# A change to a kernel

A Trainium2 kernel in raw Bass. Each change is traced through the code before it is run; then its result is given, and at the end why.

## The inputs

From the reference program:

~~~python
D_MODEL = 1024
BATCH = 1
SEQ = 1024
DEPTH = 1
N_MIXERS = 3
MEM_LEN = 256
EPS = 1e-6
A_HEADS = 4
A_DQK = D_MODEL // 8
A_DV = D_MODEL // A_HEADS
A_CHUNK = 64
A_CONV = 4
A_IN = 2 * A_HEADS * A_DQK + 2 * A_HEADS * A_DV + 2 * A_HEADS
B_HEADS = 4
B_DK = D_MODEL // 8
B_DV = D_MODEL // B_HEADS
B_RANK = 16
B_TAU = 16.0
B_CHUNK = 32
B_IN = 2 * B_HEADS * B_DK + 2 * B_HEADS * B_DV + B_RANK
C_GROUP = 16
C_GROUPS = D_MODEL // C_GROUP
C_STATE = 64
DT_MIN = 1e-3
DT_MAX = 1e-1
X_HEADS = 4
X_DH = D_MODEL // X_HEADS
D_FF = ((8 * D_MODEL + 3 * 256 - 1) // (3 * 256)) * 256
kernel_name = 'hybrid_mlstm_gla_s5_xattn_swiglu'
F32 = jnp.float32
~~~

The reference program's inputs, by name, type and shape:

~~~text
x: float32 [1, 1024, 1024]
mem: float32 [1, 256, 1024]
norm_mix: float32 [1, 1024]
norm_x: float32 [1, 1024]
norm_ffn: float32 [1, 1024]
norm_mem: float32 [1024]
norm_final: float32 [1024]
a_w_in: float32 [1, 1024, 3080]
a_conv_w: float32 [1, 4, 1024]
a_gate_b: float32 [1, 8]
a_norm: float32 [1, 1024]
a_w_out: float32 [1, 1024, 1024]
b_w_in: float32 [0, 1024, 3088]
b_gate_w2: float32 [0, 16, 512]
b_gate_b: float32 [0, 512]
b_norm: float32 [0, 1024]
b_w_out: float32 [0, 1024, 1024]
c_w_in: float32 [0, 1024, 1024]
c_lam_re: float32 [0, 64, 64]
c_lam_im: float32 [0, 64, 64]
c_log_dt: float32 [0, 64]
c_b_re: float32 [0, 64, 64, 16]
c_b_im: float32 [0, 64, 64, 16]
c_c_re: float32 [0, 64, 16, 64]
c_c_im: float32 [0, 64, 16, 64]
c_d: float32 [0, 1024]
c_w_gate: float32 [0, 1024, 1024]
c_b_gate: float32 [0, 1024]
c_w_out: float32 [0, 1024, 1024]
x_w_q: float32 [1, 1024, 1024]
x_w_kv: float32 [1, 1024, 2048]
x_w_o: float32 [1, 1024, 1024]
f_w_gate: float32 [1, 1024, 2816]
f_w_up: float32 [1, 1024, 2816]
f_w_down: float32 [1, 2816, 1024]
~~~

## The kernel

This version passes the check below. Parts that the changes do not touch are left out, as marked.

~~~python
import concourse.bass as bass
from concourse import mybir
from contextlib import ExitStack
F32, F32R = mybir.dt.float32, mybir.dt.float32r
ALU = mybir.AluOpType
ACT = mybir.ActivationFunctionType
AX = mybir.AxisListType.X
P = 128
EPS = 1e-6
LOWEST = -3.0e38
def build_block(nc, x, mem, norm_mix, norm_x, norm_ffn, norm_mem, norm_final, a_w_in, a_conv_w, a_gate_b,
                a_norm, a_w_out, x_w_q, x_w_kv, x_w_o, f_w_gate, f_w_up, f_w_down, out):
    S, D = x.shape[1], x.shape[2]
    M = mem.shape[1]
    KT = D // P
    TT = S // P
# ... lines 17 to 19 left out
    H = a_gate_b.shape[1] // 2
# ... lines 21 to 31 left out
    STRIPS = [("qk", 0), ("v", 0), ("o", 0)]
    for h in range(1, H):
        STRIPS += [("qk", h), ("v", h), ("o", h), ("wo", h - 1)]
    STRIPS += [("mk", j) for j in range(H)] + [("wo", H - 1)] + [("mv", j) for j in range(H)] + [("q", 0)]
# ... lines 36 to 43 left out
    AT = {s: n for n, s in enumerate(STRIPS)}
    assert NF % 2 == 0
    NGROUPS = {"qk": 4, "v": 4, "o": 4, "wo": 16, "mk": 1, "mv": 1, "q": 4, "xo": 16,
               "gate": 4, "up": 4, "down": 16, "last": 24}
    BY_ACT = {"v", "o", "mk", "mv", "q", "gate"}
    FIRST, FREED, took = {}, [], {"act": 0, "dve": 0, "up": 0}
    GROUPS = [(n, r) for n, (kind, _) in enumerate(STRIPS) for r in range(NGROUPS[kind])]
    at = GROUPS.index((NF, 0))
# ... lines 52 to 54 left out
        kind = STRIPS[n][0]
        if r == 0:
            FIRST[n] = GI[n, 0]
        who = "act" if kind in BY_ACT else "up" if kind == "up" else "dve"
        took[who] += 1
        FREED.append((who, took[who]))
# ... lines 61 to 67 stand in the diff
        DMAS.append((int(n in RAW2), dmas[n in RAW2]))
    PER_LOOP = {"strip": 6, "group": 48, "act": 8, "dve": 32, "up": 8}
    PARTS = {}
    def part(kind, h, r, what):
        PARTS.setdefault((AT[kind, h], r), []).append(what)
    for step, (kind, r) in enumerate([("v", 1), ("v", 2), ("v", 3), ("o", 0), ("o", 1), ("o", 3)]):
# ... lines 74 to 80 left out
    part("wo", H - 2, 3, ("memturn", 0, None))
    for p in range(3):
        part("wo", H - 2, 5 + 4 * p, ("scan", H - 1, p))
    for p in range(3, NP):
        part("mk", (p - 3) // 2, (0, "mid")[(p - 3) % 2], ("scan", H - 1, p))
# ... lines 86 to 100 left out
    part("wo", H - 1, 10, ("sumsq", 1, 0))
    part("wo", H - 1, 13, ("spread", 1, 0))
    part("wo", H - 1, 14, ("pieces", 2, (2,)))
    part("wo", H - 1, 15, ("pieces", 2, (3,)))
    part("mv", 0, "mid", ("pieces", 2, (4, 5, 6, 7)))
    part("mv", 0, "end", ("sumsq", 1, 1))
    part("mv", 1, "end", ("spread", 1, 1))
    part("mv", 2, "mid", ("pieces", 3, (2, 3, 4, 5)))
    part("mv", 3, "mid", ("pieces", 3, (6, 7)))
    part("mv", 3, "end", ("pieces", 2, LATE))
    part("mv", 3, "end", ("pieces", 3, LATE))
    part("xo", H - 1, 10, ("sumsq", 2, 0))
    part("xo", H - 1, 12, ("spread", 2, 0))
    for i in range(4):
        part("xo", H - 1, 12 + i, ("pieces", 4, (2 * i, 2 * i + 1)))
# ... lines 116 to 124 left out
    def run_parts(n, r, todo):
        for what, a, b in PARTS.get((n, r), []):
            todo[what](a, b)
# ... lines 128 to 130 left out
    def cols(w, at, width=SW):
# ... lines 132 to 135 left out
    with ctx:
        def sb(name, shape, dt=F32):
            return ctx.enter_context(nc.sbuf_tensor(name, shape, dt))
        def sem(name):
            return ctx.enter_context(nc.semaphore(name))
        NORM_X, NORM_F, A_NORM, NORM_M, CONV = 0, KT, 2 * KT, 3 * KT, 4 * KT
        NVEC = CONV + TAPS * KT
# ... lines 143 to 151 left out
        SG = sb("SG", [P, 2, S])
        YH = sb("YH", [P, 2, S], F32R)
        YL = sb("YL", [P, 2, S], F32R)
# ... lines 155 to 158 left out
        vcols = sb("vcols", [P, NVEC])
# ... lines 160 to 188 left out
        yf = sb("yf", [P, 2, P])
        ccol = sb("ccol", [P, 2, 6])
        acol8 = sb("acol8", [P, 2, 8])
        PS = ctx.enter_context(nc.psum_tensor("PS", [P, 8, HALF], F32))
        X0, X1, X2, X3 = (PS[:, NB + i, :] for i in range(4))
# ... lines 194 to 200 left out
        gain_out = SG[:, 0, :]
        tri = SG[:, 1, 0:P]
        cmax = SG[0:R, 1, HALF:HALF + 2 * (64 + P)].rearrange("r (a t) -> r a t", a=2)
# ... lines 204 to 209 left out
        QH = [VV[:, 1].rearrange("p t d -> p (t d)")[:, 0:2 * S].rearrange("p (a s) -> p a s", a=2), SG[:, :, :]]
# ... lines 211 to 213 left out
        sqb = [None, halves(SG[:, 1, :]), halves(QK[:, 0, 0, :])]
        xnf = [SG[:, 0, 0:HALF], SG[:, 0, HALF:], acc[:, 0, :], acc[:, 1, :]]
        xnf = [xnf, xnf, [flat(VV[:, 1])[:, i * HALF:(i + 1) * HALF] for i in range(4)]]
        rdiag = QK[:, 1, 0, 0:HALF].rearrange("p (t s) -> p t s", t=HALF // P)
        sqsum = [None, halves(QK[:, 1, 1, :]), SG[:, :, HALF:]]
        wgp = YH[:, 0, :].rearrange("p (k g) -> p k g", k=KT)
# ... lines 220 to 244 left out
        s_mm = sem("s_mm")
# ... lines 246 to 248 left out
        s_qk = sem("s_qk")
        s_gpe = sem("s_gpe")
        s_gd = sem("s_gd")
        s_ga = sem("s_ga")
# ... lines 253 to 258 stand in the diff
        s_xlp = sem("s_xlp")
        s_wdma2 = sem("s_wdma2")
        s_ex1 = sem("s_ex1")
        s_sg = sem("s_sg")
        s_sacc = sem("s_sacc")
        s_mu = sem("s_mu")
        s_st = sem("s_st")
# ... lines 266 to 278 left out
        s_tr = sem("s_tr")
        s_yf = sem("s_yf")
        s_yh = sem("s_yh")
        s_yl = sem("s_yl")
# ... lines 283 to 321 left out
        def strip_lo_ready(eng, n):
            eng.wait_ge(s_wlo, n + 1)
            if n in LO_SHARED:
                eng.wait_ge(s_wlod, LO_SHARED.index(n) + 1)
        def raw_of(n):
            return raw_v[RAW2[n]] if n in RAW2 else raw[:, :]
        def strip_src(kind, h):
            c3 = raw_of(AT[kind, h]).rearrange("p (k n) -> p k n", k=KT)
            r3 = raw_of(AT[kind, h]).rearrange("p (k n) -> p k n", k=2)
# ... lines 331 to 333 left out
            if kind in ("wo", "xo"):
                return [(r3, rows(a_w_out if kind == "wo" else x_w_o, h * SW))]
            w, at = {"v": (a_w_in, V0), "o": (a_w_in, O0), "mk": (x_w_kv, 0), "mv": (x_w_kv, D),
# ... lines 337 to 339 left out
        def _(sp):
            def load_strip(n):
                before = [m for m in range(n) if (m in RAW2) == (n in RAW2)]
                if before:
                    strip_lo_ready(sp, before[-1])
                if n == AT["mk", 1]:
                    sp.wait_ge(s_xs, MT)
                    sp.wait_ge(s_sq, TT + MT)
                if n == AT["mv", 0]:
                    sp.wait_ge(s_b, TT * H)
                for dst, src in strip_src(*STRIPS[n]):
                    sp.dma_start(dst, src).then_inc(s_wdma2 if n in RAW2 else s_wdma, 16)
            for t in range(TT):
                if t >= 4:
# ... lines 354 to 366 stand in the diff
                if n == AT["wo", H - 2]:
                    sp.wait_ge(s_b, TT * (H - 1))
                    sp.dma_start(gain_mem, norm_mem.rearrange("(o d) -> o d", o=1).to_broadcast([P, D])).then_inc(s_gain, 16)
                    for t in range(MT):
                        sp.dma_start(mxin[:, t, :], mem_t[t]).then_inc(s_min[t], 16)
                load_strip(n)
# ... lines 373 to 400 left out
        def _(pool):
            gp = nc.gpsimd
            gp.memset(ident[:, :], 0.0).then_inc(s_const, 1)
            gp.memset(ones[:, :], 1.0).then_inc(s_const, 1)
            gp.memset(tri, 1.0).then_inc(s_const, 1)
            gp.memset(causal[:, :], -LOWEST).then_inc(s_const, 1)
            gp.memset(half_neg[:, :], -0.5).then_inc(s_const, 1)
            gp.memset(YH[:, 0, :].bitcast(F32), 0.0).then_inc(s_const, 1)
            gp.memset(cmax, LOWEST).then_inc(s_const, 1)
            pool.wait_ge(s_const, 7)
            gp.affine_select(out=ident[:, :], in_=ident[:, :], compare_op=ALU.not_equal, fill=1.0, base=0,
                             pattern=[[-1, P]], channel_multiplier=1).then_inc(s_const, 1)
            gp.affine_select(out=causal[:, :], in_=causal[:, :], compare_op=ALU.is_ge, fill=0.0, base=0,
                             pattern=[[1, P]], channel_multiplier=-1).then_inc(s_const, 1)
            gp.affine_select(out=tri, in_=tri, compare_op=ALU.is_ge, fill=0.0, base=0,
                             pattern=[[1, P]], channel_multiplier=-1).then_inc(s_const, 1)
            def rms(t, count):
                pool.wait_ge(s_sq, TT + count)
                gp.tensor_scalar(stat[:, t, 1:2], stat[:, t, 0:1], 1.0 / D, EPS, ALU.mult, ALU.add).then_inc(s_ms, 1)
                pool.wait_ge(s_ms, count)
                gp.tensor_tensor(stat[:, t, 2:3], stat[:, t, 1:2], half_neg[:, 0:1], ALU.pow).then_inc(s_rs, 1)
            def split_lo_half(n, u):
                pool.wait_ge(s_whi, n + 1)
                at = slice(u * KT * P, (u + 1) * KT * P)
# ... lines 425 to 436 stand in the diff
                    pool.wait_ge(s_hsq, e + 1)
                    gp.tensor_scalar(cc[:, 3:4], cc[:, 2:3], 1.0 / DV, EPS, ALU.mult, ALU.add).then_inc(s_hm, 1)
                    pool.wait_ge(s_hm, e + 1)
# ... lines 440 to 451 stand in the diff
            def sumsq(which, half):
                c = 2 * which + half
                if which:
                    pool.wait_ge(s_ns, c - 1)
                else:
                    pool.wait_ge(s_sq, NT * (half + 1))
                gp.tensor_scalar(nmean[:, half, :], nsum[:, half, :], 1.0 / D, EPS, ALU.mult, ALU.add).then_inc(s_nm, 1)
                pool.wait_ge(s_nm, c + 1)
                if which:
                    pool.wait_ge(s_rd, c - 1)
                gp.tensor_tensor(nrms[:, half, :], nmean[:, half, :], half_neg[:, :], ALU.pow).then_inc(s_nr, 1)
            def pieces(c, ks):
                for k in ks:
                    if LO[c, k][0] == "pool":
                        hi, lo, full = norm_in(c, k)
                        pool.wait_ge(s_xh, PAT[c, k] + 1)
                        gp.tensor_tensor(lo, full, hi.bitcast(F32), ALU.subtract).then_inc(s_xlp, 1)
# ... lines 469 to 478 stand in the diff
                kind, h = STRIPS[n]
                for r in range(NGROUPS[kind]):
                    run_parts(n, r, todo)
                    if r < 2:
                        split_lo_half(n + 1, r)
                    if NGROUPS[kind] == 1:
                        run_parts(n, "mid", todo)
                        if n + 1 not in LO_SHARED:
                            split_lo_half(n + 1, 1)
                run_parts(n, "end", todo)
            def ffn_lo(j, i=None, rs=range(4)):
                k = 0 if i is None else i
                for r in rs:
                    c = 4 * j + r
                    pool.wait_ge(s_yh, Y_FFN + c + 1 + 8 * k)
                    nt, at = r % 2, (r // 2) * HALF
                    gp.tensor_tensor(YL[:, nt, at:at + HALF], acc[:, r % 2, :],
                                     YH[:, nt, at:at + HALF].bitcast(F32), ALU.subtract).then_inc(s_yl, 1)
            split_lo(NF + 1)
            sumsq(2, 1)
            ffn_lo(0, rs=(0,))
            pieces(5, (0, 1))
            ffn_lo(0, rs=(1,))
            pieces(5, range(2, KT))
# ... lines 503 to 514 left out
        def _(act):
            sc = nc.scalar
            def split_hi(n, i=None):
                k = 0 if i is None else i
                act.wait_ge((s_wdma, s_wdma2)[DMAS[n][0]], 16 * DMAS[n][1] + 16 * PER_LOOP["strip"] * k)
                if n >= 2:
                    act.wait_ge(s_mm, used(n - 2) + PER_LOOP["group"] * k)
                sc.activation(WH[:, n % 2, :], raw_of(n), ACT.Copy).then_inc(s_whi, 1)
            def square_tile(t, src, junk_out, count, dst=None):
                if count > 1:
                    act.wait_ge(s_sq, count - 1)
                sc.activation(junk_out, src, ACT.Square, accum_out=stat[:, t, 0:1] if dst is None else dst).then_inc(s_sq, 1)
            def gates(step, b):
                if step == 1:
                    act.wait_ge(s_gd, 1)
                    sc.activation(gt1[:, :], gt2[:, :], ACT.Exp).then_inc(s_ga, 1)
                    act.wait_ge(s_ga, 1)
                    sc.activation(gt2[:, :], gt1[:, :], ACT.Ln, bias=1.0).then_inc(s_ga, 1)
                if step == 4:
                    act.wait_ge(s_gd, 5)
                    sc.activation(decay[:, :], gt1[:, :], ACT.Exp).then_inc(s_ga, 1)
                    sc.activation(wa[:, :], gt2[:, :], ACT.Exp).then_inc(s_ga, 1)
                if step == 5:
# ... lines 538 to 543 stand in the diff
                        act.wait_ge(s_ga, 5)
                        act.wait_ge(s_gd, 6)
                    act.wait_ge(s_mu, e + 1)
                    if e >= 1:
# ... lines 548 to 550 left out
                    sc.activation(wT[:, :], X0[:, 0:P], ACT.Exp, scale=-1.0, bias=acol[:, e:e + 1]).then_inc(s_wt, 1)
                    sc.activation(wi[:, :], X0[:, 0:P], ACT.Exp, scale=-1.0, bias=mprev[:, e:e + 1]).then_inc(s_wi, 1)
                    sc.activation(ks[:, :], X0[:, P:2 * P], ACT.Copy, scale=wa[:, e:e + 1]).then_inc(s_ks, 1)
                if 1 <= p <= TT:
                    e = h * TT + p - 1
                    act.wait_ge(s_hs, e + 1)
                    if e >= 1:
                        act.wait_ge(s_hsq, e)
# ... lines 559 to 571 stand in the diff
                    if t == 0:
                        act.wait_ge(s_b, TT * (H - 1))
                    square_tile(t, mxin[:, t, :], mjunk, TT + t + 1)
            def memturn(a, b):
                act.wait_ge(s_mm, used(AT["o", H - 1]))
                for t in range(MT):
                    act.wait_ge(s_turn, TT + t + 1)
                    for q in range(2):
                        sc.activation(MH[:, 4 * q:4 * q + 4, t * P:(t + 1) * P],
                                      PS[:, NB + 2 * t + q, :].rearrange("p (k s) -> p k s", k=4),
                                      ACT.Copy).then_inc(s_mh, 1)
            def square(n, r):
                which, half, k = ("wo", "xo").index(STRIPS[n][0]) + 1, r // KT, r % KT
                adds = (KT - 1) * (2 * (which - 1) + half)
                act.wait_ge(s_fd, FREED[FIRST[n] + r][1])
                if r == 0 and which == 1:
                    act.wait_ge(s_yf, H * TT)
# ... lines 589 to 594 left out
                sc.activation(sqb[which][:, k % 2, :] if k else sqsum[which][:, half, :],
                              xT[:, k, half * HALF:(half + 1) * HALF], ACT.Square).then_inc(s_sqn, 1)
            def pieces(c, ks):
                for k in ks:
                    if c == 2 and k == EARLY[0]:
                        act.wait_ge(s_mm, used(AT["o", H - 1]))
                    if c == 2 and k == LATE[0]:
                        act.wait_ge(s_mm, used(AT["mv", H - 1]))
                    if c == 4 and k == 0:
                        act.wait_ge(s_mm, used(AT["q", H - 1]))
                    act.wait_ge(s_xnf, PAT[c, k] + 1)
                    hi, lo, full = norm_in(c, k)
                    sc.activation(hi, full, ACT.Copy).then_inc(s_xh, 1)
            def attn(h, p):
                if p < 4:
# ... lines 610 to 613 left out
                    for j in range(2):
                        sc.activation(ptok[:, e % 2, j * M:(j + 1) * M], PS[:, NB + e % 2, j * M:(j + 1) * M], ACT.Exp,
                                      scale=XSCALE, bias=acol8[:, e % 2, 2 + j:3 + j],
                                      accum_out=acol8[:, e % 2, 4 + j:5 + j]).then_inc(s_ex, 1)
                if p in (3, 5):
                    for dt in range(2):
                        c = 4 * h + 2 * (p // 2 - 1) + dt
                        act.wait_ge(s_pv, c + 1)
                        if dt == 0:
                            n = AT["wo", H - 1] if h == 0 else AT["xo", h - 1]
                            act.wait_ge(s_mm, FIRST[n] + KT if p == 3 else used(n))
                        at = (p // 2 - 1) * HALF
                        sc.activation(YH[:, dt, at:at + HALF], (X3, X0)[dt], ACT.Copy).then_inc(s_yh, 1)
            todo = {"gates": gates, "scan": scan, "memnorm": memnorm, "memturn": memturn,
                    "sumsq": lambda a, b: None, "spread": lambda a, b: None, "pieces": pieces, "attn": attn}
            def evac(n, r):
# ... lines 630 to 632 left out
                if kind == "qk":
# ... lines 634 to 638 left out
                    sc.activation(QK[:, h % 2, r % 2, at:at + HALF], acc[:, r % 2, :], ACT.Tanh, scale=0.5).then_inc(s_ex1, 1)
# ... lines 640 to 642 left out
                act.wait_ge(s_mm, g + 1)
                if kind == "v":
                    if r == 0 and h >= 2:
                        act.wait_ge(s_b, TT * (h - 1))
                    sc.activation(VV[:, h % 2, 2 * r:2 * r + 2, 0:DV], bank.rearrange("p (t d) -> p t d", t=2),
                                  ACT.Copy).then_inc(s_fa, 1)
                elif kind == "o":
                    if r == 0 and h == 0:
                        act.wait_ge(s_gd, 5)
                    if r == 0 and h >= 1:
                        act.wait_ge(s_yf, TT * h)
                    sc.activation(SG[:, r % 2, (r // 2) * HALF:(r // 2 + 1) * HALF], bank,
                                  ACT.Tanh, scale=0.5).then_inc(s_fa, 1)
                elif kind == "mk":
# ... lines 657 to 659 left out
                    sc.activation(KM[:, 2 * h:2 * h + 2, :], bank.rearrange("p (t d) -> p t d", t=2),
                                  ACT.Copy).then_inc(s_fa, 1)
                elif kind == "mv":
                    sc.activation(VM[:, :, h * SW:(h + 1) * SW], bank.rearrange("p (t d) -> p t d", t=2),
                                  ACT.Copy).then_inc(s_fa, 1)
                elif kind == "q":
# ... lines 666 to 671 left out
                    sc.activation(QH[h % 2][:, r % 2, (r // 2) * HALF:(r // 2 + 1) * HALF], bank,
                                  ACT.Copy).then_inc(s_fa, 1)
            def square_x(t):
                act.wait_ge(s_xin[t % 4], 16 * (t // 4 + 1))
                square_tile(t, xin[t % 4], junk, t + 1, nsum[:, t // NT, t % NT:t % NT + 1])
            def half_tile(t):
                act.wait_ge(s_turn, t + 1)
                dst, src = tile_of(t, 0, 4)
# ... lines 680 to 688 stand in the diff
                    square_x(4 + k // 2)
                    half_tile(4 + k // 2)
                if k in (4, 5):
                    square_x(2 + k)
# ... lines 693 to 695 left out
            pieces(1, range(KT))
            for n in range(NF):
                kind, h = STRIPS[n]
                for r in range(NGROUPS[kind]):
                    run_parts(n, r, todo)
                    if r == 0:
                        split_hi(n + 1)
                    if NGROUPS[kind] == 1:
                        run_parts(n, "mid", todo)
# ... lines 705 to 708 left out
                    elif (kind, h) == ("wo", H - 1) or (kind, h) == ("xo", H - 1) and r < KT:
# ... lines 710 to 712 left out
                run_parts(n, "end", todo)
            def silu_first(r):
                g = GI[NF, r]
                act.wait_ge(s_mm, g + 1)
                if r == 2:
                    act.wait_ge(s_ssq, 4)
                sc.activation(SG[:, r % 2, (r // 2) * HALF:(r // 2 + 1) * HALF], PS[:, g % NB, :], ACT.Silu).then_inc(s_fa, 1)
            def gate_evac(n, j, i):
                for r in range(4):
                    g = FIRST[n] + r
                    act.wait_ge(s_mm, g + 1 + PER_LOOP["group"] * i)
                    if r == 0:
                        act.wait_ge(s_hf, 4 * j + 8 * i)
                    sc.activation(SG[:, r % 2, (r // 2) * HALF:(r // 2 + 1) * HALF], PS[:, g % NB, :],
                                  ACT.Silu).then_inc(s_fa, 1)
            def ffn_hi(j, down, i=None, rs=range(4)):
                k = 0 if i is None else i
                for r in rs:
                    act.wait_ge(s_hf, 4 * j + r + 1 + 8 * k)
                    if r == 0:
                        act.wait_ge(s_mm, used(down) + PER_LOOP["group"] * k)
                    nt, at = r % 2, (r // 2) * HALF
                    sc.activation(YH[:, nt, at:at + HALF], acc[:, r % 2, :], ACT.Copy).then_inc(s_yh, 1)
            for r in range(KT, 2 * KT):
                square(NF - 1, r)
                if r == KT + 2:
                    split_hi(NF + 1)
# ... lines 740 to 742 left out
            pieces(5, (0, 1))
            ffn_hi(0, NF - 1, rs=(1,))
            pieces(5, range(2, KT))
            silu_first(2)
            silu_first(3)
            split_hi(NF + 2)
            ffn_hi(0, NF - 1, rs=(2, 3))
            with act.Fori(0, NJ // 2) as i:
                for u in range(2):
                    n = NF + 2 + 3 * u
                    split_hi(n + 1, i)
                    gate_evac(n, 1 + u, i)
                    split_hi(n + 2, i)
                    split_hi(n + 3, i)
# ... lines 757 to 761 left out
        def _(dve):
# ... lines 763 to 768 left out
            def gates(step, b):
# ... lines 770 to 772 left out
                if step == 1:
# ... lines 774 to 783 left out
                    v.scalar_tensor_tensor(out=gt2[:, :], in0=lf[:, :], scalar=-1.0, in1=lf[:, :], op0=ALU.mult,
# ... lines 785 to 787 left out
                    v.tensor_tensor(lf[:, :], lf[:, :], gt2[:, :], ALU.subtract).then_inc(s_gd, 1)
                if step == 2:
                    dve.wait_ge(s_gpe, 3)
                    v.tensor_copy(bcum[:, :], X1[:, 0:R])
                    link(v.tensor_copy(gtot[:, :], X1[:, R:2 * R]))
                    v.tensor_tensor(acol[:, :], ig[:, :], bcum[:, :], ALU.subtract).then_inc(s_gd, 1)
                if step == 3:
# ... lines 795 to 800 left out
                    v.tensor_scalar(gt1[0:R, :], ident[0:R, 0:R], cmax[:, a, 64 + P - 1:64 + P], None,
                                    ALU.mult).then_inc(s_gd, 1)
                if step == 4:
# ... lines 804 to 811 left out
                    v.tensor_tensor(gt1[:, :], mprev[:, :], mulast[:, :], ALU.subtract)
                    link(v.tensor_tensor(gt2[:, :], acol[:, :], mulast[:, :], ALU.subtract))
                    link(v.tensor_tensor(ig[0:R, :], mprev[0:R, :], ident[0:R, 0:R], ALU.mult))
# ... lines 815 to 818 left out
                    dve.wait_ge(s_gpe, 6)
                    v.tensor_tensor(mulast[:, :], bcum[:, :], X3[:, R:2 * R], ALU.add).then_inc(s_gd, 1)
            def scan(h, p):
                if 2 <= p <= TT + 1:
# ... lines 823 to 828 stand in the diff
                    v.tensor_tensor(wT[:, :], wT[:, :], causal[:, :], ALU.min).then_inc(s_mask, 1)
                    dve.wait_ge(s_st, e + 1)
                    dve.wait_ge(s_mask, e + 1)
                    if e >= 1:
                        dve.wait_ge(s_b, e)
                    v.scalar_tensor_tensor(out=wT[:, :], in0=X1[:, 2 * P:3 * P], scalar=QSCALE, in1=wT[:, :], op0=ALU.mult,
                                           op1=ALU.mult).then_inc(s_pt, 1)
# ... lines 836 to 838 left out
                    v.scalar_tensor_tensor(out=qs[:, :], in0=QK[:, h % 2, 0, p * P:(p + 1) * P], scalar=QSCALE,
                                           in1=wi[:, :], op0=ALU.mult, op1=ALU.mult).then_inc(s_qs, 1)
                if 1 <= p <= TT:
# ... lines 842 to 846 left out
                    elif c < TT - 1:
                        dve.wait_ge(s_cst, h * (TT - 1) + c)
                        v.scalar_tensor_tensor(out=Cst[:, :], in0=Cst[:, :], scalar=decay[:, e:e + 1],
                                               in1=X3[:, 0:DV + 1], op0=ALU.mult, op1=ALU.add).then_inc(s_cst, 1)
                    link(v.tensor_scalar(cc[:, 0:1], X2[:, DV:DV + 1], -1.0, emm[:, e:e + 1], ALU.mult, ALU.max))
                    link(v.tensor_tensor(cc[:, 1:2], X2[:, DV:DV + 1], cc[:, 0:1], ALU.max))
                    link(v.reciprocal(cc[:, 5:6], cc[:, 1:2]))
# ... lines 854 to 871 stand in the diff
                dve.wait_ge(s_ex1, c + 1)
                v.scalar_tensor_tensor(out=dst, in0=dst, scalar=1.0, in1=acc[:, r % 2, :], op0=ALU.add,
                                       op1=ALU.mult).then_inc(s_qk, 1)
            def finish_o(n, r):
                dst = SG[:, r % 2, (r // 2) * HALF:(r // 2 + 1) * HALF]
                dve.wait_ge(s_fa, FREED[FIRST[n] + r][1])
                v.tensor_scalar(dst, dst, 0.5, 0.5, ALU.mult, ALU.add).then_inc(s_sg, 1)
            def memnorm(a, b):
                dve.wait_ge(s_gain, 16)
                for t in range(MT):
                    dve.wait_ge(s_rs, t + 1)
                    v.scalar_tensor_tensor(out=mxs[:, t, :], in0=mxin[:, t, :], scalar=stat[:, t, 2:3], in1=gain_mem,
                                           op0=ALU.mult, op1=ALU.mult).then_inc(s_xs, 1)
            def memturn(a, b):
                for t in range(MT):
                    for q in range(2):
                        dve.wait_ge(s_mh, 2 * t + q + 1)
                        at = slice(t * P, (t + 1) * P)
                        v.tensor_tensor(ML[:, 4 * q:4 * q + 4, at], PS[:, NB + 2 * t + q, :].rearrange("p (k s) -> p k s", k=4),
                                        MH[:, 4 * q:4 * q + 4, at].bitcast(F32), ALU.subtract).then_inc(s_ml, 1)
# ... lines 892 to 898 left out
            def sumsq(which, half):
                c = 2 * which + half
                dve.wait_ge(s_ssq, c - 1)
                dve.wait_ge(s_nm, c - 1)
                v.tensor_copy(nsum[:, half, :], X2[:, 0:NT]).then_inc(s_ns, 1)
            def spread(which, half):
# ... lines 905 to 910 left out
                v.tensor_tensor(rdiag, ident[:, :].rearrange("p (o s) -> p o s", o=1).to_broadcast([P, NT, P]),
                                nrms[:, half, :].rearrange("p (t o) -> p t o", o=1).to_broadcast([P, NT, P]),
                                ALU.mult).then_inc(s_rd, 1)
            waiting = []
            def make_lo():
# ... lines 916 to 918 left out
                v.tensor_tensor(lo, full, hi.bitcast(F32), ALU.subtract).then_inc(s_xl, 1)
            def pieces(c, ks):
                for k in ks:
                    i = PAT[c, k]
                    if k == (EARLY if c in (2, 3) else range(KT))[0]:
                        dve.wait_ge(s_rt, c + 1)
                        if c == 1:
                            dve.wait_ge(s_xta, 4)
                    if i >= 4:
                        lo_ready(dve, *PIECES[i - 4])
                    hi, lo, full = norm_in(c, k)
                    gain = (NORM_M, NORM_X, NORM_F)[c // 2] + k
                    v.scalar_tensor_tensor(out=full, in0=xT[:, k, (c % 2) * HALF:(c % 2 + 1) * HALF],
                                           scalar=vcols[:, gain:gain + 1], in1=PS[:, BC[c], :], op0=ALU.mult,
                                           op1=ALU.mult).then_inc(s_xnf, 1)
                    if waiting:
                        make_lo()
                    if LO[c, k][0] == "dve":
                        waiting.append((c, k))
                    if (c, k) in ((0, KT - 1), (1, KT - 1), (3, LATE[1])) and waiting:
                        make_lo()
            def attn(h, p):
                if 1 <= p <= 4:
# ... lines 942 to 944 left out
                    for j in range(2):
                        last = v.tensor_scalar(ptok[:, e % 2, j * M:(j + 1) * M], ptok[:, e % 2, j * M:(j + 1) * M],
                                               acol8[:, e % 2, 6 + j:7 + j], None, ALU.mult)
                    last.then_inc(s_pn, 1)
                if p < 4:
# ... lines 950 to 952 left out
                    v.tensor_scalar(acol8[:, e % 2, 2:4], acol8[:, e % 2, 0:2], -XSCALE, None, ALU.mult).then_inc(s_mx, 1)
# ... lines 954 to 961 left out
                if p in (3, 5):
                    for dt in range(2):
                        c = 4 * h + 2 * (p // 2 - 1) + dt
                        dve.wait_ge(s_yh, H * TT + c + 1)
                        at = (p // 2 - 1) * HALF
                        v.tensor_tensor(YL[:, dt, at:at + HALF], (X3, X0)[dt], YH[:, dt, at:at + HALF].bitcast(F32),
                                        ALU.subtract).then_inc(s_yl, 1)
            todo = {"gates": gates, "scan": scan, "memnorm": memnorm, "memturn": memturn,
                    "sumsq": sumsq, "spread": spread, "pieces": pieces, "attn": attn}
            def add_residual(g, r, k=0):
                dve.wait_ge(s_mm, g + 1 + PER_LOOP["group"] * k)
                xt = xT[:, r % KT, (r // KT) * HALF:(r // KT + 1) * HALF]
                v.tensor_tensor(xt, PS[:, g % NB, :], xt, ALU.add).then_inc(s_fd, 1)
            def evac(n, r):
                kind, h = STRIPS[n]
                g = FIRST[n] + r
                if kind == "qk":
                    c, a, half = 4 * h + r, acc[:, r % 2, :], r // 2
                    bank = PS[:, g % NB, :]
                    tap = lambda j: vcols[:, CONV + KT * j + (r % 2) * H + h:CONV + KT * j + (r % 2) * H + h + 1]
                    dve.wait_ge(s_mm, g + 1)
                    if c >= 2:
                        dve.wait_ge(s_qk, c - 1)
                    link(v.tensor_scalar(a, bank, tap(TAPS - 1), None, ALU.mult))
                    for j in range(TAPS - 2, -1, -1):
                        lag = TAPS - 1 - j
                        ins = v.scalar_tensor_tensor(out=a[:, lag:], in0=bank[:, 0:HALF - lag], scalar=tap(j),
                                                     in1=a[:, lag:], op0=ALU.mult, op1=ALU.add)
                        if half:
                            link(ins)
                            ins = v.scalar_tensor_tensor(out=a[:, 0:lag], in0=halo[:, r % 2, TAPS - 1 - lag:], scalar=tap(j),
                                                         in1=a[:, 0:lag], op0=ALU.mult, op1=ALU.add)
# ... lines 994 to 1000 left out
                elif kind == "v" and r == 0:
                    finish_qk(h, 3)
                elif kind == "o" and r == 3:
                    for q in range(4):
                        finish_o(n, q)
                elif kind not in BY_ACT:
# ... lines 1007 to 1014 left out
            v.tensor_copy(vcols[:, :], PS[:, 2, 0:NVEC]).then_inc(s_vc, 1)
            dve.wait_ge(s_vc, 1)
            spread(0, 0)
            for k in range(KT):
                pieces(0, (k,))
# ... lines 1020 to 1028 left out
            v.tensor_tensor(wgp[:, :, 2 * H:4 * H], wg_raw, wgp[:, :, 0:2 * H].bitcast(F32), ALU.subtract).then_inc(s_wgs, 1)
            pieces(1, range(KT))
# ... lines 1031 to 1034 left out
                v.memset(VV[:, par, :, DV:DV + 1], 1.0).then_inc(s_ones, 1)
            for n in range(NF):
                kind, h = STRIPS[n]
                with_squares = kind in ("wo", "xo") and h == H - 1
# ... lines 1039 to 1049 stand in the diff
                        add_squares(which, (r - 1) // KT, (r - 1) % KT)
                if with_squares and which == 1:
                    add_squares(1, 1, KT - 1)
                run_parts(n, "end", todo)
            def up_evac(n, j, i=None, rs=range(4)):
                k = 0 if i is None else i
                for r in rs:
                    g = GI[n, r]
                    dve.wait_ge(s_mm, g + 1 + PER_LOOP["group"] * k)
                    dve.wait_ge(s_fa, FREED[GI[AT["gate", j], r]][1] + PER_LOOP["act"] * k)
                    if j >= 1 or r >= 2:
                        dve.wait_ge(s_yl, Y_FFN + 4 * j + r - 1 + 8 * k)
                    ins = v.tensor_tensor(acc[:, r % 2, :], PS[:, g % NB, :],
                                          SG[:, r % 2, (r // 2) * HALF:(r // 2 + 1) * HALF], ALU.mult)
# ... lines 1064 to 1069 left out
            sumsq(2, 1)
            spread(2, 1)
            up_evac(NF + 1, 0, rs=(0,))
            pieces(5, (0, 1))
            up_evac(NF + 1, 0, rs=(1,))
            pieces(5, range(2, KT))
# ... lines 1076 to 1081 left out
            def finish_out(t):
# ... lines 1083 to 1085 left out
                v.scalar_tensor_tensor(out=fout[t % 4], in0=out_banks(t), scalar=stat[:, t, 2:3], in1=gain_out,
                                       op0=ALU.mult, op1=ALU.mult).then_inc(s_xs, 1)
            n = len(STRIPS) - 1
            dve.wait_ge(s_gain, 32)
            for r in range(24):
                ft, at, width = last_tile(r)
                dve.wait_ge(s_mm, FIRST[n] + r + 1)
# ... lines 1093 to 1099 left out
        def _(pe):
            mm = nc.tensor.matmul
            def wait_strip(n, k=0):
                pe.wait_ge(s_whi, n + 1 + PER_LOOP["strip"] * k)
                if n in LO_SHARED:
                    strip_lo_ready(pe, n)
                else:
                    pe.wait_ge(s_wlo, n + 1 + PER_LOOP["strip"] * k)
# ... lines 1108 to 1124 left out
            def rowt(n, kk, ft):
                at = kk * D + ft * P
# ... lines 1127 to 1131 left out
            def group(n, r, k=0, before=None, mid=None):
# ... lines 1133 to 1136 left out
                if kind in ("wo", "xo", "down"):
                    at = (r // KT) * HALF
                    last = product(bank, [(rowt(n, kk, r % KT), (YH[:, kk, at:at + HALF], YL[:, kk, at:at + HALF]))
                                          for kk in range(2)])
                elif kind == "v":
                    for t in range(2):
                        at = (2 * r + t) * P
                        last = product(bank[:, t * DV:(t + 1) * DV], [(xpart(kk, at, P), col(n, kk, 0, SW)) for kk in range(KT)])
                elif kind == "mv":
                    for t in range(2):
                        if t:
                            mid()
                        last = product(bank[:, t * DV:(t + 1) * DV], [(mpart(kk, t * P, P), col(n, kk, 0, SW)) for kk in range(KT)])
                elif kind == "mk":
                    for t in range(2):
                        if t:
                            mid()
                        last = product(bank[:, t * M:(t + 1) * M], [(col(n, kk, t), mpart(kk, 0, M)) for kk in range(KT)])
                else:
                    at = (r // 2) * HALF
                    order = range(KT) if before is None else EARLY + LATE
                    last = product(bank, [(col(n, kk, r % 2), xpart(kk, at, HALF)) for kk in order], before)
                last.then_inc(s_mm, 1)
            def two_groups(n, half, c, between=None):
                for r in (2 * half, 2 * half + 1):
                    wait_bank(GI[n, r])
                for kk in range(KT):
                    if between is not None:
                        between(kk)
                    lo_ready(pe, c, kk)
                    xh, xl = xpart(kk, half * HALF, HALF)
                    for r in (2 * half, 2 * half + 1):
                        bank = PS[:, GI[n, r] % NB, :]
                        wh, wl = col(n, kk, r % 2)
                        mm(bank, wh, xh, start=(kk == 0), stop=False)
                        mm(bank, wh, xl, start=False, stop=False)
                        last = mm(bank, wl, xh, start=False, stop=(kk == KT - 1))
                        if kk == KT - 1:
                            last.then_inc(s_mm, 1)
            def gates(step, b):
                if step == 0:
                    pe.wait_ge(s_wgs, 1)
                    for half in range(NHALF):
                        for kk in range(KT):
# ... lines 1181 to 1190 left out
                if step == 2:
                    pe.wait_ge(s_gd, 2)
                    mm(X1[:, 0:R], tri, lf[:, :], start=True, stop=True)
                    mm(X1[:, R:2 * R], ones[:, :], lf[:, :], start=True, stop=True).then_inc(s_gpe, 1)
# ... lines 1195 to 1203 left out
            def scan(h, p):
                if p >= 3:
# ... lines 1206 to 1208 left out
                    if e >= 1:
                        pe.wait_ge(s_yf, e)
                    for kk in range(2):
                        last = nc.tensor.transpose(X1[:, kk * P:(kk + 1) * P], hs[:, e % 2, kk * P:(kk + 1) * P], ident[:, :])
                    last.then_inc(s_tr, 1)
                if p < TT:
# ... lines 1215 to 1220 left out
                    if p == 0:
                        pe.wait_ge(s_qk, 4 * (h + 1))
                        if h >= 1:
                            pe.wait_ge(s_yf, h * TT)
# ... lines 1225 to 1229 left out
                    mm(X1[:, 2 * P:3 * P], k_t, QK[:, h % 2, 0, at], start=True, stop=True).then_inc(s_st, 1)
                if 1 <= p <= TT:
# ... lines 1232 to 1239 left out
                    if c == 0:
                        pe.wait_ge(s_fa, FREED[FIRST[AT["v", h]] + 3][1])
# ... lines 1242 to 1249 left out
            def memturn(a, b):
                for t in range(MT):
                    pe.wait_ge(s_xs, t + 1)
                    if t == 0:
                        pe.wait_ge(s_yf, TT * (H - 1))
# ... lines 1255 to 1258 left out
            def sumsq(which, half):
                c = 2 * which + half
                pe.wait_ge(s_sacc, (KT - 1) * (c - 1))
                if c == 2:
                    pe.wait_ge(s_yf, H * TT)
                else:
                    pe.wait_ge(s_ns, c - 2)
                if c == 4:
                    pe.wait_ge(s_pa, 4 * H)
                for t in range(NT):
                    last = mm(X2[:, t:t + 1], sqsum[which][:, half, t * P:(t + 1) * P], ones[:, 0:1], start=True, stop=True)
                last.then_inc(s_ssq, 1)
            def spread(which, half):
# ... lines 1272 to 1278 left out
                if c == 4:
                    pe.wait_ge(s_yl, H * TT + 4 * H)
                mm(PS[:, BC[c], :], ones[:, :], rdiag.rearrange("p t s -> p (t s)"), start=True, stop=True).then_inc(s_rt, 1)
            def attn(h, p):
                if p < 4:
# ... lines 1284 to 1288 left out
                    if p == 0 and h:
                        pe.wait_ge(s_yl, H * TT + 4 * h)
                    if p == 0:
                        pe.wait_ge(s_fa, FREED[FIRST[AT["q", h]] + 3][1])
                    for j in range(2):
                        at = slice((2 * p + j) * P, (2 * p + j + 1) * P)
                        for kk in range(2):
                            last = mm(PS[:, NB + e % 2, j * M:(j + 1) * M], QH[h % 2][:, kk, at], KM[:, 2 * h + kk, :],
                                      start=(kk == 0), stop=(kk == 1))
# ... lines 1298 to 1308 left out
                if p in (3, 5):
                    half = p // 2 - 1
                    pe.wait_ge(s_pa, 4 * h + 2 * half + 2)
                    for dt in range(2):
                        c = 4 * h + 2 * half + dt
                        if c == 0:
                            pe.wait_ge(s_yf, H * TT)
                        if c >= 2:
                            pe.wait_ge(s_yl, H * TT + c - 1)
# ... lines 1318 to 1323 left out
            todo = {"gates": gates, "scan": scan, "memnorm": lambda a, b: None, "memturn": memturn, "sumsq": sumsq,
                    "spread": spread, "pieces": lambda a, b: None, "attn": attn}
# ... lines 1326 to 1338 left out
            pe.wait_ge(s_vec, 80)
            nc.tensor.transpose(PS[:, 2, 0:NVEC], vrows, ident[0:NVEC, 0:NVEC]).then_inc(s_vturn, 1)
            spread(0, 0)
            turn_x(4)
# ... lines 1343 to 1354 stand in the diff
                kind, h = STRIPS[n]
                for r in range(NGROUPS[kind]):
                    if n == 0:
                        continue
                    run_parts(n, r, todo)
                    if r == 0:
                        wait_strip(n)
                        if kind == "mk" and h == 0:
                            pe.wait_ge(s_ml, 2 * MT)
                    if kind == "wo" and r in (0, KT):
                        pe.wait_ge(s_yl, TT * h + TT // 2 * (r // KT + 1))
                    if kind == "xo" and r in (0, KT):
                        pe.wait_ge(s_yl, H * TT + 4 * h + 2 * (r // KT + 1))
                    if kind == "q" and h == 0 and r % 2 == 0:
                        group(n, r, before=2 + r // 2)
                    else:
                        group(n, r, mid=lambda: run_parts(n, "mid", todo))
                run_parts(n, "end", todo)
            def ffn_strip(n, i=None, lo=None):
                k = 0 if i is None else i
                wait_strip(n, k)
                if lo is not None:
                    pe.wait_ge(s_yl, lo + 8 * k)
                for r in range(NGROUPS[STRIPS[n][0]]):
# ... lines 1379 to 1381 left out
            sumsq(2, 1)
# ... lines 1383 to 1405 left out
            for r in range(24):
                if r in (0, KT):
                    pe.wait_ge(s_yl, Y_FFN + 4 * NJ - (0 if r else 2))
# ... lines 1409 to 1412 left out
                product(PS[:, (FIRST[n] + r) % NB, 0:width],
                        [(rowt(n, kk, ft), (YH[:, kk, at:at + width], YL[:, kk, at:at + width])) for kk in range(2)]).then_inc(s_mm, 1)
# ... lines 1415 to 1433 left out
~~~

## The check

Each version is built for the chip and then run in the instruction-level simulator with its race detector on. The run must end, and the outputs must be finite and agree with the reference within bounds. A version can fail by a data race, a semaphore race, a deadlock, NaN or inf, wrong values, a read of memory that it has not written, or a refusal by the build. The simulator fills memory that was never written with NaN and refuses most reads of bytes that still belong to an earlier tile. The race detector takes semaphore waits and drains, with what follows from them, as order. Queue order serves between TensorE's matmuls and transposes, except in the row-tile case below; on another engine it does not order a compute instruction's write after an earlier compute instruction's read, whatever the distance. It also counts as data races, when nothing orders them, two engines on one PSUM bank and 32-partition quadrant, reads included; two matmuls from different row tiles of one tiling mode into one bank and quadrant; and two Pool instructions in which different Q7 cores both read or both write the same 16 partitions, the cores being counted from each operand's start partition. A wait on an engine's compute instruction covers its earlier compute instructions. Most reads of SBUF or PSUM bytes last written under another tensor's name are refused, padding included.

## Change 1, to the kernel above

~~~diff
--- before.py
+++ after.py
@@ -61,7 +61,7 @@
     used = lambda n: GI[n, NGROUPS[STRIPS[n][0]] - 1] + 1
     NB = 4
     RAW2 = {AT["mk", 1]: 0, AT["mk", 3]: 0, AT["mv", 0]: 1, AT["mv", 2]: 1, AT["q", 0]: 1}
-    LO_SHARED = [AT["mv", 1], AT["mv", 2], AT["mv", 3], AT["q", 0]]
+    LO_SHARED = [AT["mk", 1], AT["mk", 2], AT["mk", 3], AT["wo", H - 1], AT["mv", 1], AT["mv", 2], AT["mv", 3], AT["q", 0]]
     DMAS, dmas = [], [0, 0]
     for n, (kind, _) in enumerate(STRIPS):
         dmas[n in RAW2] += 2 if kind == "qk" else 1
@@ -253,6 +253,7 @@
         s_ones = sem("s_ones")
         s_gr = sem("s_gr")
         s_xta = sem("s_xta")
+        s_wl0 = sem("s_wl0")
         s_wlod = sem("s_wlod")
         s_mh = sem("s_mh")
         s_ml = sem("s_ml")
@@ -354,13 +355,12 @@
                     sp.wait_ge(s_turn, t - 3)
                     sp.wait_ge(s_sq, t - 3)
                 sp.dma_start(xin[t % 4], x_t[t]).then_inc(s_xin[t % 4], 16)
-                if t == 1:
-                    load_strip(0)
                 if t == 3:
                     for v, at, n in ((norm_x, NORM_X, KT), (norm_ffn, NORM_F, KT), (a_norm, A_NORM, KT), (norm_mix, NORM_M, KT)):
                         sp.dma_start(vrows[at:at + n, :], v[0].rearrange("(k p) -> k p", p=P)).then_inc(s_vec, 16)
                     sp.dma_start(vrows[CONV:CONV + TAPS * KT, :],
                                  a_conv_w[0].rearrange("j (k p) -> (j k) p", p=P)).then_inc(s_vec, 16)
+                    load_strip(0)
                     sp.dma_start(wg_raw, cols(a_w_in, G0, 2 * H)).then_inc(s_wg, 16)
                     sp.dma_start(gbias[:, :], a_gate_b[0:1, :].to_broadcast([P, 2 * H])).then_inc(s_gb, 16)
             for n in range(1, NF):
@@ -425,12 +425,20 @@
                 last = gp.tensor_tensor(WL[:, n % 2, at], raw_of(n)[:, at], WH[:, n % 2, at].bitcast(F32), ALU.subtract)
                 if u or n in LO_SHARED:
                     last.then_inc(s_wlo, 1)
+                elif n == 0:
+                    last.then_inc(s_wl0, 1)
             def split_lo(n, i=None):
                 k = 0 if i is None else i
                 pool.wait_ge(s_whi, n + 1 + PER_LOOP["strip"] * k)
                 gp.tensor_tensor(WL[:, n % 2, :], raw[:, :], WH[:, n % 2, :].bitcast(F32),
                                  ALU.subtract).then_inc(s_wlo, 1)
             def scan(h, p):
+                if p >= 3:
+                    e = h * TT + p - 3
+                    pool.wait_ge(s_yh, e + 1)
+                    at = (p - 3) * P
+                    gp.tensor_tensor(YL[:, :, at:at + P], yf[:, :, :], YH[:, :, at:at + P].bitcast(F32),
+                                     ALU.subtract).then_inc(s_yl, 1)
                 if 1 <= p <= TT:
                     e = h * TT + p - 1
                     cc = ccol[:, e % 2, :]
@@ -440,12 +448,6 @@
                     if e >= 2:
                         pool.wait_ge(s_hn, e - 1)
                     gp.tensor_tensor(cc[:, 4:5], cc[:, 3:4], half_neg[:, 0:1], ALU.pow).then_inc(s_hr, 1)
-                if p >= 3:
-                    e = h * TT + p - 3
-                    pool.wait_ge(s_yh, e + 1)
-                    at = (p - 3) * P
-                    gp.tensor_tensor(YL[:, :, at:at + P], yf[:, :, :], YH[:, :, at:at + P].bitcast(F32),
-                                     ALU.subtract).then_inc(s_yl, 1)
             def memnorm(a, b):
                 for t in range(MT):
                     rms(t, t + 1)
@@ -469,10 +471,11 @@
             todo = {"scan": scan, "memnorm": memnorm, "sumsq": sumsq, "pieces": pieces}
             for what in ("gates", "memturn", "spread", "attn"):
                 todo[what] = lambda a, b: None
+            sumsq(0, 0)
             split_lo_half(0, 0)
-            sumsq(0, 0)
+            pieces(0, range(4))
             split_lo_half(0, 1)
-            pieces(0, range(KT))
+            pieces(0, range(4, KT))
             sumsq(0, 1)
             pieces(1, range(KT))
             for n in range(NF):
@@ -538,6 +541,13 @@
                     act.wait_ge(s_gd, 6)
                     sc.activation(emm[:, :], mulast[:, :], ACT.Exp, scale=-1.0).then_inc(s_ga, 1)
             def scan(h, p):
+                if p >= 3:
+                    e = h * TT + p - 3
+                    act.wait_ge(s_yf, e + 1)
+                    if p == 3 and h >= 1:
+                        act.wait_ge(s_mm, used(AT["wo", h - 1]))
+                    at = (p - 3) * P
+                    sc.activation(YH[:, :, at:at + P], yf[:, :, :], ACT.Copy).then_inc(s_yh, 1)
                 if p < TT:
                     e = h * TT + p
                     if e == 0:
@@ -559,13 +569,6 @@
                     if e >= 2:
                         act.wait_ge(s_hm, e - 1)
                     sc.activation(hsj[:, :], hs[:, e % 2, :], ACT.Square, accum_out=ccol[:, e % 2, 2:3]).then_inc(s_hsq, 1)
-                if p >= 3:
-                    e = h * TT + p - 3
-                    act.wait_ge(s_yf, e + 1)
-                    if p == 3 and h >= 1:
-                        act.wait_ge(s_mm, used(AT["wo", h - 1]))
-                    at = (p - 3) * P
-                    sc.activation(YH[:, :, at:at + P], yf[:, :, :], ACT.Copy).then_inc(s_yh, 1)
             def memnorm(a, b):
                 for t in range(MT):
                     act.wait_ge(s_min[t], 16)
@@ -680,9 +683,9 @@
                 sc.activation(dst, src, ACT.Copy).then_inc(s_xta, 1)
             square_x(0)
             square_x(1)
-            split_hi(0)
             square_x(2)
             square_x(3)
+            split_hi(0)
             for k in range(KT):
                 pieces(0, (k,))
                 if k in (1, 3):
@@ -823,6 +826,19 @@
                     e = h * TT + p - 2
                     dve.wait_ge(s_hr, e + 1)
                     v.tensor_scalar(hs[:, e % 2, :], hs[:, e % 2, :], ccol[:, e % 2, 4:5], None, ALU.mult).then_inc(s_hn, 1)
+                if p >= 3:
+                    e, at = h * TT + p - 3, (p - 3) * P
+                    dve.wait_ge(s_tr, e + 1)
+                    dve.wait_ge(s_st, h * TT + min(p + 1, TT))
+                    if p == 3:
+                        dve.wait_ge(s_sg, 4 * (h + 1))
+                    if e >= 1:
+                        dve.wait_ge(s_yl, e)
+                    for kk in range(2):
+                        gain = vcols[:, A_NORM + 2 * h + kk:A_NORM + 2 * h + kk + 1]
+                        last = v.scalar_tensor_tensor(out=yf[:, kk, :], in0=X1[:, kk * P:(kk + 1) * P], scalar=gain,
+                                                      in1=SG[:, kk, at:at + P], op0=ALU.mult, op1=ALU.mult)
+                    last.then_inc(s_yf, 1)
                 if p < TT:
                     e = h * TT + p
                     dve.wait_ge(s_wt, e + 1)
@@ -854,18 +870,6 @@
                     if e >= 2:
                         dve.wait_ge(s_tr, e - 1)
                     v.tensor_scalar(hs[:, e % 2, :], X2[:, 0:DV], cc[:, 5:6], None, ALU.mult).then_inc(s_hs, 1)
-                if p >= 3:
-                    e, at = h * TT + p - 3, (p - 3) * P
-                    dve.wait_ge(s_tr, e + 1)
-                    if p == 3:
-                        dve.wait_ge(s_sg, 4 * (h + 1))
-                    if e >= 1:
-                        dve.wait_ge(s_yl, e)
-                    for kk in range(2):
-                        gain = vcols[:, A_NORM + 2 * h + kk:A_NORM + 2 * h + kk + 1]
-                        last = v.scalar_tensor_tensor(out=yf[:, kk, :], in0=X1[:, kk * P:(kk + 1) * P], scalar=gain,
-                                                      in1=SG[:, kk, at:at + P], op0=ALU.mult, op1=ALU.mult)
-                    last.then_inc(s_yf, 1)
             def finish_qk(h, r):
                 c, at = 4 * h + r, (r // 2) * HALF
                 dst = QK[:, h % 2, r % 2, at:at + HALF]
@@ -1039,11 +1043,13 @@
                 which = 1 if kind == "wo" else 2
                 for r in range(NGROUPS[kind]):
                     run_parts(n, r, todo)
-                    if n + 1 in LO_SHARED:
+                    if kind == "mk":
+                        run_parts(n, "mid", todo)
+                    if n + 1 in LO_SHARED and r == 0:
                         dve.wait_ge(s_whi, n + 2)
                         v.tensor_tensor(WL[:, (n + 1) % 2, KT * P:], raw_of(n + 1)[:, KT * P:],
                                         WH[:, (n + 1) % 2, KT * P:].bitcast(F32), ALU.subtract).then_inc(s_wlod, 1)
-                    if NGROUPS[kind] == 1:
+                    if kind == "mv":
                         run_parts(n, "mid", todo)
                     evac(n, r)
                     if with_squares and (r - 1) % KT and 1 < r <= (2 * KT if which == 1 else KT):
@@ -1343,12 +1349,13 @@
             turn_x(5)
             def late_tiles(kk):
                 if kk == 4:
+                    wait_strip(0)
                     turn_x(6)
                 if kk == 6:
                     turn_x(7)
                 if kk == 7:
                     spread(0, 1)
-            wait_strip(0)
+            pe.wait_ge(s_wl0, 1)
             two_groups(0, 0, 0, late_tiles)
             two_groups(0, 1, 1)
             for n in range(NF):
~~~

### Trace

1. The diff in order.
- `LO_SHARED` grows from 4 strips to 8. It touches `WL`, `s_wlo`, `s_wlod`.
- New semaphore `s_wl0`.
- SP: `load_strip(0)` moves from t == 1 to t == 3, after the vector DMAs.
- Pool: `split_lo_half(0, 0)` increments `s_wl0`. The `p >= 3` block of `scan` (YL) moves to the front.
- Pool prologue: `sumsq(0, 0)` first, then half 0, pieces 0-3, half 1, pieces 4-7.
- ACT: the `p >= 3` block (YH) moves to the front of `scan`; `split_hi(0)` follows `square_x(3)`.
- DVE: the `yf` block moves ahead of the `p < TT` block and gains a wait on `s_st`.
- DVE strip loop: for mk, the mid parts precede the split; the split runs only at r == 0.
- PE: waits `s_wl0` >= 1 before `two_groups(0, 0, 0, ...)`; `wait_strip(0)` moves to kk == 4.

2. Strip numbers with H = 4: wo2 = 14, mk0-3 = 15-18, wo3 = 19, mv0-3 = 20-23, q0 = 24. So `LO_SHARED` = [16,17,18,19,21,22,23,24].
Each member follows a one-group strip. Pool at n = 15 runs `split_lo_half(16, 0)`, which increments `s_wlo` to 17, and skips half 1. At n = 18 the same holds for strip 19 (`s_wlo` 20). Strip 20 is not shared: its predecessor wo3 runs both halves and increments only at u = 1 (`s_wlo` 21). One increment per strip holds throughout.
DVE splits upper halves at n = 15, 16, 17, 18, giving `s_wlod` 1 to 4, then 5 to 8 at n = 20 to 23. `LO_SHARED.index(n) + 1` gives the same numbers.

3. Is raw overwritten while DVE reads it? Raw holds 15, 17, 19, 21, 23; raw_v[0] holds 16, 18; raw_v[1] holds 20, 22, 24. Load 18 waits through `strip_lo_ready(sp, 16)`: `s_wlo` 17 and `s_wlod` 1. Load 19 waits `s_wlod` 2, load 20 waits `s_wlod` 3 and load 21 `s_wlod` 4.
DVE's read follows `dve.wait_ge(s_whi, n + 2)`, and ACT's `split_hi` waited for the DMA. ACT also waited `used(n - 2)`, which frees `WL`. ACT's next write of that `WH` slot waits for PE matmuls that follow `strip_lo_ready`. These accesses are closed.

4. Does the DVE split deadlock with the scan? At n = 15, DVE runs the r = 0 part, mid, then waits `s_whi` >= 17. ACT's `split_hi(16)` stands before ACT's mid part and needs `used(14)` and load 16, which waits for `s_xs` and `s_sq` from memnorm, ahead of this point. At n = 18, `split_hi(19)` needs `used(17)` and load 19, both reachable. PE needs the DVE half only at strip n + 1. There is no cycle.

5. Prologue weights. `KT*P` = 1024 elements, and a row of strip 0 is 8 blocks of 256, so half 0 is kk 0-3. PE waits `s_wl0` 1 and reads kk 0-3. Pool's `split_lo_half` waited `s_whi` 1, so `WH` is ordered through Pool. At kk == 4, `between(kk)` runs `wait_strip(0)` before the matmul, covering half 1. `s_wl0` has one increment: u = 0, n = 0, reached through the `elif`.

6. Can that prologue hang? ACT reaches `s_sq` 4 before waiting for strip 0, whose DMAs are issued without a wait at t == 3; `DMAS[0]` asks for 32, from two DMAs. Pool `sumsq(0, 0)` needs `s_sq` 4. Pool pieces 0-3 need ACT copies 0-3; ACT between them asks for `s_turn` 5, and for 6 after copy 3, and PE does turn_x(4) and turn_x(5) before its `s_wl0` wait. PE turn_x(6) now follows `s_wlo` 1, which follows pieces 0-3. ACT needs tiles 6 and 7 turned only after that stretch in the printed lines. DVE's matching half-tile lines are left out; nothing printed puts tile 6 before piece 3. SP tiles 6 and 7 wait only `s_turn` 3 and 4 and matching `s_sq`. It drains.

7. The moved `yf` block. Bank X1 holds transposes in 0:2P and the score product in 2P:3P. DVE now reads 0:2P before it would have waited `s_st`. Does PE write 2P:3P in the same bank meanwhile? The Trainium skill's PSUM page says that disjoint columns of one bank and quadrant still collide. The new wait is `s_st` >= `h * TT + min(p + 1, TT)`: at h = 0, p = 3 it asks 4, product 3. At p = 7 it is 8, and at p = 8 to 10 stays 8. PE's next X1 write is the transpose of p + 1, waiting `s_yf` e + 1, the count this block gives. Closed.

8. The reverse direction: PE's transpose at step p waits `s_yf` >= e, formerly signalled at the end of DVE step p - 1, after the `s_pt` instruction read X1[:, 2P:3P]. Now it is signalled before that read. Does another wait cover it? Lines 1206 to 1208 are left out.
A count settles part of it. At h = 0, p = 3, e = 0 there is no `s_yf` wait, and for h >= 1, p = 3 the value h*TT was reached a head earlier. In neither case did `s_yf` cover the read of step 2, while `s_hn` comes before it. The passing kernel therefore needs a separate order from `s_pt` ahead of the transpose, within those three lines. One general wait fits them; their exact form remains unseen. On the printed evidence no race follows.

9. X2 and X3: PE's second block at p = 2 writes them with no transpose wait before it, so the earlier kernel needed its own order on `hs` and `Cst`; losing coverage from `s_yf` does not remove that one.

10. Does the new order hang the scan? Step 4: DVE `yf` needs transpose (needs `s_hn` 2 from DVE step 3, `s_yf` 1), product 4, and `s_yl` 1. Pool gives `s_yl` 1 at its step 3 after `s_yh` 1, which ACT gives at its step 3 after `s_yf` 1. Product 4 is issued after PE transposes and the X0 writes, which need ACT's step 3 reads; ACT performs these after its YH copy of step 3. ACT step 4 waits `s_yf` 2, and then makes wT for DVE's later block. Each wait points backward in the new order. Left-out lines 1215 to 1229 would have to await ACT's step 4 to form a cycle, and nothing printed suggests it.
The last step p = 10 contains only the `yf` block on DVE, so head-end waits on `s_yf` TT*(h+1) still cover the whole head.

11. Buffers in the moved blocks. DVE overwrites `yf` after `s_yl` e, which follows Pool's read and, through `s_yh`, ACT's read. YH at p == 3 still waits `used(AT["wo", h - 1])`; scan(3, 3) sits at mk0, after wo2. Pool's `cc[:, 3:4]` rewrite at e is ordered by `s_hsq` e + 1, which follows DVE `s_hn` of e - 1 and hence `s_hr`. ACT operations at p >= 3 now follow `s_yf` of the same step, which is later than all of DVE's step p - 1; no older order is lost.

12. Weighing: counts, halves and raw reuse are consistent. The riskiest new access is the early DVE read of X1, closed by the `s_st` wait; the residual risk is the left-out order before the transpose in step 8. The forecast is a pass, with a data race as the alternative.

Verdict before the run: it passes the check (chance of passing: 82 in 100).

### Result

The version passed the check.

## Why change 1 passed

A near version failed with a data race:

~~~text
PsumBankConflict: PSUM bank conflict (core 0): DVE READ(PS) and the earlier PE WRITE(PS) both use PSUM bank 5, partitions 0-31, and nothing orders them: the earlier instruction is PE instruction #587 and engine DVE is only synchronized with PE instructions through #584.
Prior Instruction I-4896 :  PE Matmult out=[dt.float32@PS_set+2816:[[4096, 128], [1, 128]]] in=[dt.float32@QK_set+384:[[4096, 128], [1, 128]], dt.float32@QK_set+1408:[[4096, 128], [1, 128]]] start_tensor_calc=True stop_tensor_calc=True tile_size=(128, 128) tile_position=(0, 0)  update:S[s_st]++1
[cut]
~~~

From that version to this one:

~~~diff
--- before.py
+++ after.py
@@ -830,4 +830,5 @@
                     e, at = h * TT + p - 3, (p - 3) * P
                     dve.wait_ge(s_tr, e + 1)
+                    dve.wait_ge(s_st, h * TT + min(p + 1, TT))
                     if p == 3:
                         dve.wait_ge(s_sg, 4 * (h + 1))
~~~

The version holds at the bank it could most easily have broken. X1 is PSUM bank 5 (`NB` is 4). PE puts the transposes in columns 0 to 255 and the score product in `X1[:, 2 * P:3 * P]`. Change 1 makes DVE read the transposes for `yf` earlier in each `scan` step. `dve.wait_ge(s_tr, e + 1)` covers the transposes, but PE issues the score product after them. The added `dve.wait_ge(s_st, h * TT + min(p + 1, TT))` covers that product: 4 at h = 0, p = 3, then up to 8 at p = 7, and still 8 at p = 8 to 10, where no new product exists. PE's next transpose into X1 waits for `s_yf`, which this same block gives.

The near version lacks only this line. Its message names a DVE read of PS against a PE matmul at element 2816, which is 5 * 512 + 256, the start of `2 * P`. That matmul carries `update:S[s_st]++1`. DVE was synchronized only through #584, likely the last transpose, and the matmul is #587. The DVE instruction is not printed; it is likely the `yf` read. The rule comes from the check and from the PSUM page: two engines on one bank and quadrant need order, even at disjoint columns.

On a chip. No chip run of this version is shown, and a pass in the simulator leaves that open.

The trace in hindsight. The forecast was right. Step 7 decided it: it found the score product sharing the bank with the transposes and closed the pair with the `s_st` wait, the very line missing from the near version. Step 8 rested on left-out lines for the order between the `s_pt` read and the next transpose. Step 10 likewise rested on left-out lines for the absence of a cycle, step 6 for DVE's half tiles, and step 9 inferred its order from the earlier kernel. The pass settles these doubts for the checker: no race or deadlock was reported. It does not show which unseen line gives the order.

To carry over. To carry over: when a change moves a PSUM read earlier on one engine, list every read or write another engine issues to that bank, disjoint columns included, and check that a wait covers the last one issued before the read and that the next one waits for the read.
